# A change to a kernel

A Trainium2 kernel in Tile. Each change is traced through the code before it is run; then its result is given, and at the end why.

## The inputs

From the reference program:

~~~python
D_MODEL = 1024
BATCH = 1
SEQ = 512
DEPTH = 2
DA_HEADS = 4
DA_QK_DIM = 64
DA_V_DIM = 2 * DA_QK_DIM
DA_ROT_DIM = DA_QK_DIM // 4
ROPE_THETA = 500000.0
Q_BLOCK = 128
RET_HEADS = 4
RET_QK_DIM = 32
RET_V_DIM = 2 * RET_QK_DIM
RET_THETA = 10000.0
RET_CHUNK = 128
POOL_GROUPS = 4
POOL_DIM = 64
POOL_WINDOWS = (2, 4, 8, 16)
DA_WIDTH = DA_HEADS * DA_V_DIM
RET_WIDTH = RET_HEADS * RET_V_DIM
POOL_WIDTH = POOL_GROUPS * POOL_DIM
MIX_WIDTH = DA_WIDTH + RET_WIDTH + POOL_WIDTH
SPLIT_SIZES = (DA_HEADS * 2 * DA_QK_DIM, DA_HEADS * 2 * DA_QK_DIM, DA_WIDTH,
               RET_HEADS * RET_QK_DIM, RET_HEADS * RET_QK_DIM, RET_WIDTH, RET_WIDTH,
               POOL_WIDTH)
IN_WIDTH = 2560
D_FF = 2816
CONV_WIDTH = 3
EPS = 1e-6
kernel_name = "hymba_style_diffattn_retention_pool_hybrid"
_drawn_inputs = setup_inputs
def setup_inputs(seed: int = 0) -> dict:
    key = jax.random.key(seed)
    ks = jax.random.split(key, 24)
    f32 = jnp.float32
    def nrm(k, shape, scale):
        return jax.random.normal(k, shape, f32) * scale
    def gain(k, shape):
        return 1.0 + 0.05 * jax.random.normal(k, shape, f32)
    L = DEPTH
    return {
        "x": nrm(ks[0], (BATCH, SEQ, D_MODEL), 1.0),
        "norm_mix_pre": gain(ks[1], (L, D_MODEL)),
        "norm_mix_post": gain(ks[2], (L, D_MODEL)),
        "w_in": nrm(ks[3], (L, D_MODEL, IN_WIDTH), D_MODEL ** -0.5),
        "lambda_q1": nrm(ks[4], (L, DA_QK_DIM), 0.1),
        "lambda_k1": nrm(ks[5], (L, DA_QK_DIM), 0.1),
        "lambda_q2": nrm(ks[6], (L, DA_QK_DIM), 0.1),
        "lambda_k2": nrm(ks[7], (L, DA_QK_DIM), 0.1),
        "diff_subln": gain(ks[8], (L, DA_V_DIM)),
        "ret_norm": gain(ks[9], (L, RET_WIDTH)),
        "pool_w": nrm(ks[10], (L, POOL_GROUPS, POOL_DIM, POOL_DIM), POOL_DIM ** -0.5),
        "pool_scale": 0.5 + 0.1 * jax.random.normal(ks[11], (L, POOL_WIDTH), f32),
        "w_out": nrm(ks[12], (L, MIX_WIDTH, D_MODEL), MIX_WIDTH ** -0.5),
        "norm_mlp_pre": gain(ks[13], (L, D_MODEL)),
        "norm_mlp_post": gain(ks[14], (L, D_MODEL)),
        "w_up": nrm(ks[15], (L, D_MODEL, 2 * D_FF), D_MODEL ** -0.5),
        "conv_w": nrm(ks[16], (L, CONV_WIDTH, 2 * D_FF), CONV_WIDTH ** -0.5),
        "conv_b": nrm(ks[17], (L, 2 * D_FF), 0.02),
        "w_down": nrm(ks[18], (L, D_FF, D_MODEL), D_FF ** -0.5),
    }
def setup_inputs(seed=0):
    import zlib
    import numpy as np
    out = dict(_drawn_inputs(seed))
    spreads = {}
    factors = {}
    for name, (base, spread) in spreads.items():
        noise = np.random.default_rng([zlib.crc32(name.encode()), seed]).standard_normal(out[name].shape)
        drawn = base * np.exp(spread * noise) if base else spread * noise
        out[name] = __import__('jax').numpy.asarray(drawn.astype(out[name].dtype))
    for name, factor in factors.items():
        out[name] = (out[name] * factor).astype(out[name].dtype)
    return out
~~~

## The kernel

This version passes the check below.

~~~python
import math
from collections import deque
from contextlib import ExitStack
import numpy as np
import concourse.bass as bass
import concourse.tile as tile
from concourse import mybir
from concourse._compat import with_exitstack
F32 = mybir.dt.float32
F32R = mybir.dt.float32r
I32 = mybir.dt.int32
AF = mybir.ActivationFunctionType
ALU = mybir.AluOpType
AX = mybir.AxisListType
PSUM = bass.MemoryType.PSUM
ORDER = mybir.DependencyInfo(mybir.DependencyClass.NoSync, mybir.DependencyReason.SCHED_ONLY)
P = 128
D = 1024
S = 512
DEPTH = 2
NT = S // P
KC = D // P
DFF = 2816
NFF = DFF // P
NG = NFF // 2
HD = 4
EPS = 1e-6
RSQRT_MAGIC = float(0x5F3759DF - (1 << 23) - (1 << 31))
ROOT = 2.0 ** -14
NEG = -1.0e30
NW = 6
FILL = 2
PER_LAYER = 2256
WARM = 10
NRAW = 3
PLACE = {
    "Q": [98, 118, 140, 161],
    "K": [171, 186, 202, 220],
    "q": [89, 103, 114, 151],
    "k": [162, 181, 208, 220],
    "a": [
        [[152, 202], [208, 214], [221, 225], [191, 214]],
        [[240, 240], [250, 224], [262, 241], [270, 272]],
        [[283, 265], [301, 299], [313, 311], [306, 327]],
        [[310, 328], [351, 337], [374, 375], [385, 381]],
    ],
    "b": [[234, 235, 232, 242], [275, 278, 280, 287], [326, 334, 338, 320], [381, 385, 388, 418]],
    "c": [[241, 236, 242, 243], [282, 260, 284, 296], [330, 342, 326, 350], [386, 402, 397, 427]],
    "e": [264, 317, 373, 452],
    "rows": 404,
    "r1": [395, 431, 465, 513],
    "r2": [425, 439, 479, 523],
    "r3": [427, 445, 497, 531],
    "r4": [491, 500, 545, 553],
    "p": [536, 558],
    "h": [617, 653, 706, 727],
    "X": [24, 46, -85, -49],
}
def place(kind, *at):
    v = PLACE[kind]
    for i in at:
        v = v[i]
    return v
_CONST_PARTS = [
    ("ident", 128), ("mask", 128), ("decay", 512), ("xi", 128), ("zeta", 4), ("bm", 4),
    ("cosa", 32), ("sina", 32), ("cosr", 64), ("sinr", 64), ("cd", 1), ("winv", 2), ("fix", 32),
]
_CONST_AT = {}
_n = 0
for _k, _w in _CONST_PARTS:
    _CONST_AT[_k] = (_n, _n + _w)
    _n += _w
NCONST = _n
STRETCH = 64
up_to_lines = lambda n: -(-n // STRETCH) * STRETCH
_PAR_PARTS = [("gmix", 8), ("gmlp", 8), ("subln", 1), ("retn", 2), ("pools", 2), ("conv", 44 * 4), ("pw", 256)]
_PAR_AT = {}
_n = 0
for _k, _w in _PAR_PARTS:
    _PAR_AT[_k] = (_n, _n + _w)
    _n += _w
NPAR = _n
def _constants():
    c = np.zeros((P, NCONST), np.float32)
    def put(name, a):
        lo, hi = _CONST_AT[name]
        c[:, lo:hi] = np.asarray(a, np.float64).reshape(P, hi - lo).astype(np.float32)
    idx = np.arange(P)
    put("ident", np.eye(P))
    put("mask", np.where(idx[None, :] <= idx[:, None], 0.0, NEG))
    log_g = np.log(1.0 - 2.0 ** (-5.0 - np.arange(4)))
    diff = idx[None, :] - idx[:, None]
    dec = np.where(diff[:, None, :] >= 0, np.exp(np.maximum(diff, 0)[:, None, :] * log_g[None, :, None]), 0.0)
    kscale = 32.0 ** -0.5
    put("decay", dec * kscale)
    hd = idx // 32
    put("xi", np.exp((idx[None, :] + 1.0) * log_g[hd][:, None]))
    put("zeta", np.exp((P - 1.0 - idx[:, None]) * log_g[None, :]) * kscale)
    put("bm", (hd[:, None] == np.arange(4)[None, :]) * 1.0)
    put("cd", np.exp(P * log_g[hd])[:, None])
    pos = np.arange(S, dtype=np.float32)
    for name, rot, theta in (("a", 16, 500000.0), ("r", 32, 10000.0)):
        inv = np.float32(theta) ** (-np.arange(0, rot, 2, dtype=np.float32) / np.float32(rot))
        ang = (pos[:, None] * inv.astype(np.float32)[None, :]).astype(np.float32).astype(np.float64)
        half = rot // 2
        for f, fn in (("cos", np.cos), ("sin", np.sin)):
            t = fn(ang).reshape(NT, P, half).transpose(1, 0, 2)
            put(f + name, t)
    wins = np.array([[2, 4], [8, 16]])
    w_of = wins[:, idx // 64].T
    put("winv", 1.0 / w_of)
    t16 = np.arange(16)
    put("fix", w_of[:, :, None] / np.minimum(t16[None, None, :] + 1, w_of[:, :, None]))
    return c
@with_exitstack
def tile_trunk(ctx: ExitStack, tc: tile.TileContext, x, xt, win, wout, wup, wdown, gpost, par, lam, const, out):
    nc = tc.nc
    te, ve, se, ge, sy = nc.tensor, nc.vector, nc.scalar, nc.gpsimd, nc.sync
    one = ctx.enter_context(tc.tile_pool(name="one", bufs=1))
    wp = ctx.enter_context(tc.tile_pool(name="wp", bufs=1))
    rp = ctx.enter_context(tc.tile_pool(name="rp", bufs=NRAW))
    t4p = ctx.enter_context(tc.tile_pool(name="t4p", bufs=2))
    t2p = ctx.enter_context(tc.tile_pool(name="t2p", bufs=1))
    sp = ctx.enter_context(tc.tile_pool(name="sp", bufs=12))
    tiny = ctx.enter_context(tc.tile_pool(name="tiny", bufs=1))
    pp = ctx.enter_context(tc.tile_pool(name="pp", bufs=1, space=PSUM))
    uid = [0]
    def nm(s):
        uid[0] += 1
        return f"{s}_{uid[0]}"
    BUFS = {"m": 4, "s": 2, "b": 1, "o": 1}
    def bank(tag, shape=(P, 512)):
        return pp.tile(list(shape), F32, tag=tag, name=nm("ps_" + tag), bufs=BUFS[tag])
    ROLES = {"any": list(range(8)), "p0": [0, 1, 2], "p1": [3, 4], "aT": [5, 6], "on": [7], "g": [2]}
    turn = {r: 0 for r in ROLES}
    def t2(role="any", w=512):
        ring = ROLES[role]
        k = ring[turn[role] % len(ring)]
        turn[role] += 1
        return t2p.tile([P, w], F32, tag=f"t2_{k}", name=nm("t2"), padded_shape=[P, 512])
    def t4():
        return t4p.tile([P, D], F32, tag="t4", name=nm("t4"))
    def small(w):
        return sp.tile([P, w], F32, tag="sm", name=nm("sm"), padded_shape=[P, 16])
    def rot_tmp():
        return one.tile([P, 512], F32, tag="rt", name=nm("rt"))
    one.tile([P, STRETCH // 2], F32, tag="edge", name="edge")
    cst = one.tile([P, up_to_lines(NCONST)], F32, tag="cst", name="cst")
    def C(name):
        lo, hi = _CONST_AT[name]
        return cst[:, lo:hi]
    ident = C("ident")
    xs = one.tile([P, NT, D], F32, tag="xs", name="xs")
    ht = one.tile([P, KC, 2, S], F32R, tag="ht", name="ht")
    hth, htl = ht[:, :, 0, :], ht[:, :, 1, :]
    units = []
    for l in range(DEPTH):
        for s in range(5):
            for j in range(4):
                units.append((win[l, s, j], ("in", l, j)))
        for k in range(KC):
            units.append((wout[l, k], ("out", l, k)))
        for g in range(NG):
            for j in range(4):
                units.append((wup[l, g, j], ("up", l, j)))
        for k in range(NFF):
            units.append((wdown[l, k], ("down", l, k)))
    NU = len(units)
    raws, halves = {}, {}
    state = {"dma": 0, "split": 0, "free": NW, "space": [], "slot": -1}
    params = {}
    LAST3 = {"out": KC - 3, "down": NFF - 3}
    def free_space(tag, n):
        a = one.tile([P, 2 * n, D], F32R, tag=tag, name=nm("space"))
        state["space"] += [(a[:, 2 * i, :], a[:, 2 * i + 1, :]) for i in range(n)]
    def load_params(l, q):
        t = one.tile([P, up_to_lines(NPAR)], F32, tag="par", name=nm("par"))
        few = _PAR_AT["conv"][0]
        q.dma_start(t[:, 0:few], par[l][:, 0:few])
        params[l] = {k: t[:, lo:hi] for k, (lo, hi) in _PAR_AT.items()}
        params[l]["rest"] = (t[:, few:NPAR], par[l][:, few:])
    def derive_params(l):
        pr = params[l]
        sy.dma_start(*pr["rest"])
        lam_init = 0.8 - 0.6 * math.exp(-0.3 * l)
        ws = tiny.tile([P, 8], F32, tag="ws", name=nm("ws"), bufs=2)
        ve.tensor_scalar(ws[:, 0:4], pr["subln"].to_broadcast([P, 4]), (1.0 - lam_init) / ROOT, None, op0=ALU.mult)
        ve.tensor_scalar(ws[:, 4:6], pr["retn"], 0.5 / ROOT, None, op0=ALU.mult)
        ve.tensor_copy(ws[:, 6:8], pr["pools"])
        pr["ws"] = ws
        tmp = rot_tmp()
        lr, lp = tmp[:, 0:256], tmp[:, 256:384]
        sy.dma_start(lr, lam[l:l + 1, :].to_broadcast([P, 256]))
        lv = lr.rearrange("p (a b d) -> p a b d", a=2, b=2)
        ve.tensor_tensor(out=lp.rearrange("p (a d) -> p a d", a=2), in0=lv[:, :, 0, :], in1=lv[:, :, 1, :], op=ALU.mult)
        ls = small(2)
        ve.tensor_reduce(ls, lp.rearrange("p (a d) -> p a d", a=2), axis=AX.X, op=ALU.add)
        le = small(2)
        se.activation(le, ls, AF.Exp)
        nl = tiny.tile([P, 1], F32, tag="nl", name=nm("nl"), bufs=2)
        ve.tensor_tensor(out=nl, in0=le[:, 1:2], in1=le[:, 0:1], op=ALU.subtract)
        ve.tensor_scalar(nl, nl, -lam_init, None, op0=ALU.add)
        pr["nlam"] = nl
    def emit_dma():
        j = state["dma"]
        if j >= NU:
            return
        state["dma"] += 1
        r = rp.tile([P, D], F32, tag="raw", name=nm("raw"))
        sy.dma_start(r, units[j][0])
        raws[j] = r
    def emit_split():
        j = state["split"]
        if j >= NU:
            return False
        kind, l, i = units[j][1]
        if i >= LAST3.get(kind, NFF):
            if not state["space"]:
                return False
            h, lo = state["space"].pop(0)
        else:
            if state["free"] == 0:
                return False
            state["free"] -= 1
            k = state["slot"] = (state["slot"] + 1) % NW
            h, lo = (wp.tile([P, D], F32R, tag=f"w{n}{k}", name=nm("w" + n)) for n in "ab")
        state["split"] += 1
        r = raws.pop(j)
        if kind == "down":
            se.copy(h, r)
            ve.tensor_tensor(out=lo, in0=r, in1=h.bitcast(F32), op=ALU.subtract)
        else:
            pr = params[l]
            if kind == "out":
                cuts = [(h, lo, r, pr["ws"][:, i:i + 1])]
            else:
                g = pr["gmix" if kind == "in" else "gmlp"]
                cuts = [(x[:, 0:512], x[:, 512:D], r[:, c * 512:(c + 1) * 512], g[:, 2 * i + c:2 * i + c + 1]) for c, x in enumerate((h, lo))]
            for a, b, x, sc in cuts:
                se.activation(a, x, AF.Copy, scale=sc)
                ve.scalar_tensor_tensor(b, x, sc, a.bitcast(F32), op0=ALU.mult, op1=ALU.subtract)
        halves[j] = [h, lo] if kind in LAST3 else [(x[:, 0:512], x[:, 512:D]) for x in (h, lo)]
        emit_dma()
        return True
    pending = deque()
    def release(j):
        assert j in halves
        del halves[j]
        kind, l, i = units[j][1]
        if i < LAST3.get(kind, NFF):
            pending.append(2)
    def tick():
        for i in range(len(pending)):
            pending[i] -= 1
        while pending and pending[0] <= 0:
            pending.popleft()
            state["free"] += 1
        emit_split()
    now = [0.0]
    last_pe = [None]
    tasks = []
    done = set()
    def in_order(r):
        if last_pe[0] is not None:
            tc.add_manual_dep(r.ins, last_pe[0].ins.name, ORDER, reason="order of TensorE")
        last_pe[0] = r
    def mm(out, lhsT, rhs, **k):
        in_order(te.matmul(out, lhsT=lhsT, rhs=rhs, **k))
    def tr(out, in_):
        in_order(te.transpose(out, in_, ident))
    def task(gen):
        tasks.append([gen, 0, ()])
        resume(tasks[-1])
    def resume(tk):
        try:
            (l, *name), tk[2] = next(tk[0])
            tk[1] = place(*name) + l * PER_LAYER
        except StopIteration:
            tasks.remove(tk)
    class ahead:
        def __init__(self, n):
            self.n = n
        def __enter__(self):
            tc.cur_priority -= self.n
        def __exit__(self, *a):
            tc.cur_priority += self.n
    def serve(columns=0):
        now[0] += columns / 512
        while True:
            due = [tk for tk in tasks if tk[1] <= now[0] and all(n in done for n in tk[2])]
            if not due:
                return
            with ahead(300):
                resume(min(due, key=lambda tk: tk[1]))
    def until(*names):
        old = now[0]
        while not all(n in done for n in names):
            now[0] = min(tk[1] for tk in tasks if all(n in done for n in tk[2]))
            serve()
        now[0] = old
    def main(fn, u, *needs):
        until(*needs)
        while u not in halves:
            if not emit_split():
                until(units[u][1])
        fn()
        tick()
    def rsqrt(v, n, z=None):
        w = small(2 * n)
        z, t = w[:, 0:n] if z is None else z, w[:, n:2 * n]
        ve.tensor_scalar(z.bitcast(I32), v.bitcast(I32), -0.5, RSQRT_MAGIC, op0=ALU.mult, op1=ALU.add)
        for c in (3.0 / 4, 3.0 / 16, 3.0 / 1024):
            if n == 1:
                ve.tensor_scalar(t, z, z, v, op0=ALU.mult, op1=ALU.mult)
                ve.tensor_scalar(z, t, c, z, op0=ALU.subtract, op1=ALU.mult)
            else:
                ve.tensor_tensor(out=t, in0=z, in1=z, op=ALU.mult)
                ve.tensor_tensor(out=t, in0=t, in1=v, op=ALU.mult)
                ve.scalar_tensor_tensor(z, t, c, z, op0=ALU.subtract, op1=ALU.mult)
        return z
    SQ = ROOT * D ** -0.5
    def row_rsqrt(ss, z=None):
        v = small(1)
        ve.tensor_scalar(v, ss[:, 0:1], EPS * ROOT * ROOT, ss[:, 1:2], op0=ALU.add, op1=ALU.add)
        return rsqrt(v, 1, z)
    def head_rsqrt(ss, n, width):
        v = small(n)
        ve.tensor_scalar(v, ss, 1.0 / width, EPS, op0=ALU.mult, op1=ALU.add)
        return rsqrt(v, n)
    def norm_token(t):
        ss = small(2)
        h = t4()
        cut = [slice(0, 512), slice(512, D)]
        for i, c in enumerate(cut):
            se.activation(h[:, c], xs[:, t, c], AF.Square, scale=SQ, accum_out=ss[:, i:i + 1])
        r = row_rsqrt(ss)
        se.activation(h[:, cut[0]], xs[:, t, cut[0]], AF.Copy, scale=r)
        ve.tensor_scalar(h[:, cut[1]], xs[:, t, cut[1]], r, None, op0=ALU.mult)
        return h
    row = {}
    def row_factors(t):
        ss = small(2)
        for i in range(2):
            scr = t2()
            se.activation(scr, xs[:, t, i * 512:(i + 1) * 512], AF.Square, scale=SQ, accum_out=ss[:, i:i + 1])
        row[t] = tiny.tile([P, 1], F32, tag=f"row{t}", name=nm("row"))
        row_rsqrt(ss, row[t])
    def transpose_token(t, h, tags):
        for half in range(2):
            b = bank(tags[half])
            for c in range(4):
                kc = half * 4 + c
                tr(b[:, c * P:(c + 1) * P], h[:, kc * P:(kc + 1) * P])
            bv = b.rearrange("p (c q) -> p c q", c=4)
            dh = hth[:, half * 4:half * 4 + 4, t * P:(t + 1) * P]
            se.copy(dh, bv)
            ve.tensor_tensor(out=htl[:, half * 4:half * 4 + 4, t * P:(t + 1) * P], in0=bv, in1=dh.bitcast(F32), op=ALU.subtract)
    def finish_token(t, ys, gp):
        ss = small(2)
        yg = [t2(), t2()]
        for h in range(2):
            scr = t2()
            se.activation(scr, ys[h], AF.Square, scale=SQ, accum_out=ss[:, h:h + 1])
        for h in range(2):
            ve.tensor_tensor(out=yg[h], in0=ys[h], in1=gp[:, h * 512:(h + 1) * 512], op=ALU.mult)
        r = row_rsqrt(ss)
        for h in range(2):
            xh = xs[:, t, h * 512:(h + 1) * 512]
            ve.scalar_tensor_tensor(xh, yg[h], r, xh, op0=ALU.mult, op1=ALU.add)
    def load_gain(row):
        g = one.tile([P, D], F32, tag="gain", name=nm("gain"))
        se.dma_start(g, gpost[row:row + 1, :].to_broadcast([P, D]))
        return g
    def mm3(ps, lh, ll, rh, rl, start, stop, **k):
        mm(ps, lhsT=lh, rhs=rh, start=start, stop=False, **k)
        mm(ps, lhsT=lh, rhs=rl, start=False, stop=False, **k)
        mm(ps, lhsT=ll, rhs=rh, start=False, stop=stop, **k)
        serve(3 * rh.shape[1])
    def item_tok(ps, j, t, u, cs=(0, 1)):
        for c in cs:
            wh, wl = halves[u][c]
            kc = 2 * j + c
            sl = slice(t * P, (t + 1) * P)
            mm3(ps, hth[:, kc, sl], htl[:, kc, sl], wh, wl, start=(kc == 0), stop=(kc == KC - 1))
    def item_feat(ps, j, ft, u, a=0, b=S, first=True, **k):
        for c in range(2):
            wh, wl = halves[u][c]
            kc = 2 * j + c
            sl = slice(ft * P, (ft + 1) * P)
            mm3(ps[:, a:b], wh[:, sl], wl[:, sl], hth[:, kc, a:b], htl[:, kc, a:b], start=(kc == 0 and first), stop=(kc == KC - 1), **k)
    CHUNKS = {0: ("c1", range(0, 4)), 1: ("c2", range(4, 6)), 2: ("c3", range(6, 7)), 3: ("c4", range(7, 8))}
    def chunk_tiles(which):
        res = {}
        for w in which:
            tg, ks = CHUNKS[w]
            if w < 2:
                both = res[tg] = one.tile([P, len(ks), 2, S], F32R, tag=tg, name=nm(tg))
                th, tl = both[:, :, 0, :], both[:, :, 1, :]
            else:
                th, tl = (one.tile([P, 1, S], F32R, tag=tg + n, name=nm(tg + n)) for n in "hl")
            for c, k in enumerate(ks):
                res[k] = (th, tl, c)
        return res
    warm = t2()
    ve.memset(warm[:, 0:256], 0.0)
    xparts = {}
    def load_xt(j):
        xparts[j] = t4()
        sy.dma_start(xparts[j], xt[j])
    def split_xt(j):
        r = xparts.pop(j)
        for c in range(2):
            dh = hth[:, 2 * j + c, :]
            se.copy(dh, r[:, c * S:(c + 1) * S])
            ve.tensor_tensor(out=htl[:, 2 * j + c, :], in0=r[:, c * S:(c + 1) * S], in1=dh.bitcast(F32), op=ALU.subtract)
    raws[0] = rp.tile([P, D], F32, tag="raw", name=nm("raw"))
    xparts[0] = t4()
    state["dma"] = 1
    load_params(0, se)
    for c in (slice(0, S), slice(S, D)):
        sy.dma_start(raws[0][:, c], units[0][0][:, c])
        sy.dma_start(xparts[0][:, c], xt[0][:, c])
    se.activation(small(1), warm[:, 0:1], AF.Exp)
    load_xt(1)
    emit_dma()
    emit_dma()
    idle = bank("o")
    wz = warm.bitcast(mybir.dt.bfloat16)
    for _ in range(WARM):
        mm(idle, lhsT=wz[:, 0:P], rhs=wz[:, 0:512], start=True, stop=True)
    def load_x(t):
        sy.dma_start(xs[:, t, :], x[t * P:(t + 1) * P, :])
        done.add((0, "xT", t))
    split_xt(0)
    emit_split()
    load_xt(2)
    load_x(0)
    split_xt(1)
    emit_split()
    load_xt(3)
    sy.dma_start(cst[:, 0:NCONST], const)
    derive_params(0)
    load_x(1)
    split_xt(2)
    emit_split()
    row_factors(0)
    row_factors(1)
    load_x(2)
    split_xt(3)
    emit_split()
    load_x(3)
    unit = [0]
    q_order = (0, 1, 2, 3)
    for l in range(DEPTH):
        pr = params[l]
        u0 = unit[0]
        ks = one.tile([P, 4, 2, S], F32R, tag="U1", name=nm("ks"))
        vv = one.tile([P, NT, 512], F32, tag="U2", name=nm("vv"))
        vr = one.tile([P, NT, 256], F32, tag="U4", name=nm("vr"))
        sg = []
        rtok = [one.tile([P, 2, 256], F32, tag=f"c{3 + f}h", name=nm("rtok")) for f in range(2)]
        pooled = []
        mixc = chunk_tiles([0, 1])
        qh, ql = mixc[0][0:2], [[(mixc["c2"].rearrange("p a b s -> p (a b) s"), 0, 4)], [(one.tile([P, 2, S], F32R, tag="gain", name=nm("ql")), 0, 2)]]
        ql[1] += [(one.tile([P, 1, S], F32R, tag=f"c{3 + f}l", name=nm("ql")), 2 + f, 3 + f) for f in range(2)]
        for m, other in ((0, slice(64, 128)), (1, slice(0, 64))):
            for tl, _, _ in ql[m]:
                ge.memset(tl[other].bitcast(F32), 0.0)
        def rope(src, groups, width, half, cos, sin):
            v = src.rearrange("p (g d) -> p g d", d=width)
            rot = v[:, :, 0:2 * half].rearrange("p g (s e) -> p g s e", s=2)
            n = groups * 2 * half
            shp = [P, groups, 2, half]
            tmp = rot_tmp()
            ct, st = tmp[:, 0:n], tmp[:, 256:256 + n]
            cv = ct.rearrange("p (g s e) -> p g s e", g=groups, s=2)
            sv = st.rearrange("p (g s e) -> p g s e", g=groups, s=2)
            cb = cos.unsqueeze(1).unsqueeze(1).to_broadcast(shp)
            sb = sin.unsqueeze(1).unsqueeze(1).to_broadcast(shp)
            ve.tensor_tensor(out=cv, in0=rot, in1=cb, op=ALU.mult)
            ve.tensor_tensor(out=sv, in0=rot, in1=sb, op=ALU.mult)
            ve.tensor_tensor(out=v[:, :, 0:half], in0=cv[:, :, 0, :], in1=sv[:, :, 1, :], op=ALU.subtract)
            ve.tensor_tensor(out=v[:, :, half:2 * half], in0=cv[:, :, 1, :], in1=sv[:, :, 0, :], op=ALU.add)
        cosa = C("cosa").rearrange("p (t e) -> p t e", t=NT)
        sina = C("sina").rearrange("p (t e) -> p t e", t=NT)
        cosr = C("cosr").rearrange("p (t e) -> p t e", t=NT)
        sinr = C("sinr").rearrange("p (t e) -> p t e", t=NT)
        turned_in = []
        def qk_done(ps, t, split):
            kind, n = ("k", t) if split is k_split else ("q", q_order.index(t))
            if len(turned_in) >= (2 if l else 3):
                until(turned_in[-2 if l else -3])
            turned_in.append((l, kind, t))
            tok = t4()[:, 0:512]
            se.activation(tok, ps, AF.Copy, scale=row[t])
            rope(tok, 8, 64, 8, cosa[:, t, :], sina[:, t, :])
            def turned():
                yield (l, kind if l else kind.upper(), n), ()
                b = bank("b")
                for h in range(4):
                    tr(b[:, h * P:(h + 1) * P], tok[:, h * P:(h + 1) * P])
                split(b.rearrange("p (h q) -> p h q", h=4), slice(t * P, (t + 1) * P))
                done.add((l, kind, t))
            task(turned())
        LO, HI = slice(0, 64), slice(64, 128)
        def q_split(bv, sl):
            for m, r in ((0, LO), (1, HI)):
                se.activation(qh[m][r, :, sl], bv[r], AF.Copy, scale=0.125)
            for m, r in ((0, LO), (1, HI)):
                for tl, a, b in ql[m]:
                    ve.scalar_tensor_tensor(tl[r, :, sl], bv[r, a:b], 0.125, qh[m][r, a:b, sl].bitcast(F32), op0=ALU.mult, op1=ALU.subtract)
            for m, r, o in ((0, LO, HI), (1, HI, LO)):
                se.copy(qh[m][o, :, sl], qh[m][r, :, sl])
        def k_split(bv, sl):
            for m, r, o in ((0, LO, HI), (1, HI, LO)):
                se.copy(ks[r, :, m, sl], bv[r])
                ve.tensor_tensor(out=ks[o, :, m, sl], in0=bv[r], in1=ks[r, :, m, sl].bitcast(F32), op=ALU.subtract)
        def v_done(ps, t):
            se.activation(vv[:, t, :], ps, AF.Copy, scale=row[t])
            done.add((l, "v", t))
        def r_done(ps, t):
            tok = rtok[t // 2][:, t % 2, :]
            se.activation(tok, ps[:, 0:256], AF.Copy, scale=row[t])
            pv = ps[:, 256:512].rearrange("p (h d) -> p h d", h=4)
            mu = small(4)
            ve.tensor_reduce(mu, pv, axis=AX.X, op=ALU.add)
            ve.tensor_scalar(mu, mu, row[t], 1.0 / 64, op0=ALU.mult, op1=ALU.mult)
            ve.scalar_tensor_tensor(vr[:, t, :].rearrange("p (h d) -> p h d", h=4), pv, row[t], mu.unsqueeze(2).to_broadcast([P, 4, 64]),
                                    op0=ALU.mult, op1=ALU.subtract)
            rope(tok, 8, 32, 16, cosr[:, t, :], sinr[:, t, :])
            done.add((l, "r", t))
            if t == NT - 1:
                task(row_line())
        rows = []
        def row_line():
            yield (l, "rows"), ()
            b = bank("b")
            for t in range(NT):
                tr(b[:, t * P:(t + 1) * P], row[t].to_broadcast([P, P]))
            rows.append(rot_tmp())
            se.copy(rows[0], b)
            done.add((l, "rows"))
        def gu_done(ps, ft):
            until((l, "rows"), (l, "a", 4 * NT - 1))
            if not sg:
                sg.append(one.tile([P, 2, S], F32, tag="gain", name=nm("sg")))
                pooled.extend(one.tile([P, S], F32, tag=f"c{3 + f}l", name=nm("pooled")) for f in range(2))
            if ft < 2:
                u, g = t2("g"), sg[0][:, ft, :]
                ve.tensor_tensor(out=u, in0=ps, in1=rows[0], op=ALU.mult)
                se.activation(g, u, AF.Tanh, scale=0.5)
                ve.scalar_tensor_tensor(g, g, 1.0, u, op0=ALU.add, op1=ALU.mult)
                done.add((l, "g", ft))
            else:
                ve.tensor_tensor(out=pooled[ft - 2], in0=ps, in1=rows[0], op=ALU.mult)
                task(pool(ft - 2))
        pa, aT_of, o_of, den = {}, {}, {}, {}
        def unit_a(h, i, m):
            n = (i + 1) * P
            if h == 0 and m == 0:
                den[i] = tiny.tile([P, 4, 2], F32, tag="den", name=nm("den"), bufs=3)
            sums, top = den[i][:, h, :], small(1)
            sb = bank("s")
            w, sl = max(n, 256), slice(i * P, (i + 1) * P)
            low = next(tl[:, h - a, sl] for tl, a, b in ql[m] if a <= h < b)
            mm(sb[:, 0:w], lhsT=qh[m][:, h, sl], rhs=ks[:, h, m, 0:w], start=True, stop=False)
            mm(sb[:, 0:w], lhsT=low, rhs=ks[:, h, m, 0:w], start=False, stop=True)
            ve.tensor_tensor(out=sb[:, n - P:n], in0=sb[:, n - P:n], in1=C("mask"), op=ALU.add)
            ve.tensor_reduce(top, sb[:, 0:n], axis=AX.X, op=ALU.max, negate=True)
            p = t2(f"p{m}")
            se.activation(p[:, 0:n], sb[:, 0:n], AF.Exp, bias=top, accum_out=sums[:, m:m + 1])
            if m == 0:
                pa[h, i] = p
                return
            rt = small(2)
            ve.reciprocal(rt[:, 0:1], sums[:, 1:2])
            ve.scalar_tensor_tensor(rt[:, 1:2], rt[:, 0:1], pr["nlam"], sums[:, 0:1], op0=ALU.mult, op1=ALU.mult)
            ve.scalar_tensor_tensor(pa[h, i][:, 0:n], p[:, 0:n], rt[:, 1:2], pa[h, i][:, 0:n], op0=ALU.mult, op1=ALU.add)
        def unit_b(h, i):
            n = (i + 1) * P
            a = pa.pop((h, i))
            b = bank("b")
            for k in range(i + 1):
                tr(b[:, k * P:(k + 1) * P], a[:, k * P:(k + 1) * P])
            aT = t2("aT")
            se.copy(aT[:, 0:n], b[:, 0:n])
            aT_of[h, i] = aT
        def unit_c(h, i):
            aT = aT_of.pop((h, i))
            if h == 0:
                o_of[i] = bank("o")
            o = o_of[i]
            for k in range(i + 1):
                mm(o[:, h * P:(h + 1) * P], lhsT=aT[:, k * P:(k + 1) * P], rhs=vv[:, k, h * P:(h + 1) * P],
                          start=(k == 0), stop=(k == i))
            if h == 3:
                v, e, s0 = small(4), small(4), den.pop(i)[:, :, 0]
                ve.scalar_tensor_tensor(e, s0, EPS, s0, op0=ALU.mult, op1=ALU.mult)
                sq = t2("p1")
                for k in range(4):
                    sl = slice(k * P, (k + 1) * P)
                    se.activation(sq[:, sl], o[:, sl], AF.Square, scale=P ** -0.5, accum_out=v[:, k:k + 1])
                ve.tensor_tensor(out=v, in0=v, in1=e, op=ALU.add)
                r = rsqrt(v, 4)
                on = t2("on")
                ve.tensor_tensor(out=on.rearrange("p (h d) -> p h d", h=4), in0=o.rearrange("p (h d) -> p h d", h=4),
                                 in1=r.unsqueeze(2).to_broadcast([P, 4, P]), op=ALU.mult)
                o_of[i] = on
        def to_mix(b, kc0, n, i):
            bv = b[:, 0:n * P].rearrange("p (c q) -> p c q", c=n)
            th, tl, _ = mixc[kc0]
            dh = th[:, 0:n, i * P:(i + 1) * P]
            se.copy(dh, bv)
            ve.tensor_tensor(out=tl[:, 0:n, i * P:(i + 1) * P], in0=bv, in1=dh.bitcast(F32), op=ALU.subtract)
        def unit_e(i):
            on = o_of.pop(i)
            b = bank("b")
            for h in range(4):
                tr(b[:, h * P:(h + 1) * P], on[:, h * P:(h + 1) * P])
            to_mix(b, 0, 4, i)
        ret = {}
        st_bd = [None]
        on_of = {}
        def ret_1(c):
            tok = rtok[c // 2][:, c % 2, :]
            b = bank("b")
            tr(b[:, 0:P], tok[:, 0:P])
            tr(b[:, P:2 * P], tok[:, P:2 * P])
            w = t4()
            qe, kq, kz = w[:, 0:512], w[:, 512:768], w[:, 768:896]
            ge.memset(qe, 0.0)
            zeta = C("zeta").unsqueeze(2).to_broadcast([P, 4, 32])
            ve.tensor_tensor(out=kz.rearrange("p (h d) -> p h d", h=4), in0=tok[:, 128:256].rearrange("p (h d) -> p h d", h=4), in1=zeta, op=ALU.mult)
            for h in range(4):
                sl = slice(32 * h, 32 * h + 32)
                se.copy(qe[sl, h * P:(h + 1) * P], b[sl, 0:P])
            ve.tensor_copy(kq[:, 0:P], b[:, P:2 * P])
            ve.tensor_tensor(out=kq[:, P:2 * P], in0=b[:, 0:P], in1=C("xi"), op=ALU.mult)
            ret[c] = (qe, kq, kz)
        def ret_2(c):
            qe, kq, kz = ret[c]
            b = bank("b")
            mm(b, lhsT=kq[:, 0:P], rhs=qe, start=True, stop=True)
            ve.tensor_tensor(out=qe, in0=b, in1=C("decay"), op=ALU.mult)
        def ret_3(c):
            ind, kq, kz = ret.pop(c)
            b = bank("b")
            if c > 0:
                mm(b[:, 0:256], lhsT=kq[:, P:2 * P], rhs=st_bd[0], start=True, stop=False, skip_group_check=True)
            for h in range(4):
                mm(b[:, 64 * h:64 * h + 64], lhsT=ind[:, h * P:(h + 1) * P], rhs=vr[:, c, 64 * h:64 * h + 64],
                          start=(c == 0), stop=True, skip_group_check=True)
            if c < NT - 1:
                bu = bank("s")
                mm(bu[:, 0:256], lhsT=kz, rhs=vr[:, c, :], start=True, stop=True)
                ns = one.tile([P, 256], F32, tag="state", name=nm("state"), bufs=2)
                bm = C("bm").unsqueeze(2).to_broadcast([P, 4, 64])
                ve.tensor_tensor(out=ns.rearrange("p (h d) -> p h d", h=4), in0=bu[:, 0:256].rearrange("p (h d) -> p h d", h=4), in1=bm, op=ALU.mult)
                if c > 0:
                    ve.scalar_tensor_tensor(ns, st_bd[0], C("cd"), ns, op0=ALU.mult, op1=ALU.add)
                st_bd[0] = ns
            oc = rtok[c // 2][:, c % 2, :]
            ov = oc.rearrange("p (h d) -> p h d", h=4)
            se.copy(oc, b[:, 0:256])
            sq = t2("p1", 256)
            se.activation(sq, oc, AF.Square)
            ss = small(4)
            ve.tensor_reduce(ss, sq.rearrange("p (h d) -> p h d", h=4), axis=AX.X, op=ALU.add)
            r = head_rsqrt(ss, 4, 64)
            ve.tensor_tensor(out=ov, in0=ov, in1=r.unsqueeze(2).to_broadcast([P, 4, 64]), op=ALU.mult)
            on_of[c] = oc
        def ret_4(c):
            oc = on_of.pop(c)
            b = bank("b")
            for f in range(2):
                tr(b[:, f * P:(f + 1) * P], oc[:, f * P:(f + 1) * P])
            tmp = t2("p1", 256)
            tv = tmp.rearrange("p (f q) -> p f q", f=2)
            sl = slice(c * P, (c + 1) * P)
            ve.tensor_tensor(out=tv, in0=b[:, 0:256].rearrange("p (f q) -> p f q", f=2), in1=sg[0][:, :, sl], op=ALU.mult)
            th, tl, _ = mixc[4]
            dh = th[:, :, sl]
            se.copy(dh, tv)
            ve.tensor_tensor(out=tl[:, :, sl], in0=tv, in1=dh.bitcast(F32), op=ALU.subtract)
        def pool_f(f):
            u = pooled[f]
            a, b2 = t2("p0"), t2("p0")
            def window(dst, src, lag, sl=slice(0, P)):
                ve.tensor_copy(dst[sl, 0:lag], src[sl, 0:lag])
                ve.tensor_tensor(out=dst[sl, lag:S], in0=src[sl, lag:S], in1=src[sl, 0:S - lag], op=ALU.add)
            window(a, u, 1)
            if f == 1:
                window(b2, a, 2)
                window(a, b2, 4)
            window(b2, a, 8 if f else 2, slice(64, 128))
            se.copy(b2[0:64, :], a[0:64, :])
            ve.tensor_tensor(out=b2[:, 0:16], in0=b2[:, 0:16], in1=C("fix")[:, 16 * f:16 * f + 16], op=ALU.mult)
            ve.scalar_tensor_tensor(u, b2, C("winv")[:, f:f + 1], u, op0=ALU.mult, op1=ALU.subtract)
        def pool_mm(f):
            b = bank("b")
            mm(b, lhsT=pr["pw"][:, f * P:(f + 1) * P], rhs=pooled[f], start=True, stop=True)
            mixc.update(chunk_tiles([2 + f]))
            dh, dl, _ = mixc[6 + f]
            se.copy(dh[:, 0, :], b)
            ve.tensor_tensor(out=dl[:, 0, :], in0=b, in1=dh[:, 0, :].bitcast(F32), op=ALU.subtract)
        heads = [(h, i) for i in range(NT) for h in range(4)]
        def scores():
            for n, (h, i) in enumerate(heads):
                for m in range(2):
                    yield (l, "a", i, h, m), (*[(l, x, t) for x in "qk" for t in range(max(i, 1) + 1)], *[(l, "b", n - 3)] * (n >= 3 and m == 0))
                    unit_a(h, i, m)
                done.add((l, "a", n))
            free_space("U1", 2)
            done.update((("out", l, 5), ("out", l, 6)))
        def turns():
            for n, (h, i) in enumerate(heads):
                yield (l, "b", i, h), ((l, "a", n), *[(l, "c", n - 2)] * (n >= 2))
                unit_b(h, i)
                done.add((l, "b", n))
        def values():
            for n, (h, i) in enumerate(heads):
                yield (l, "c", i, h), ((l, "b", n), *[(l, "v", t) for t in range(i + 1)], *[(l, "e", i - 1)] * (h == 3 and i > 0))
                unit_c(h, i)
                done.add((l, "c", n))
                if h == 3:
                    done.add((l, "o", i))
            free_space("U2", 1)
            done.add(("out", l, 7))
        def outputs():
            for i in range(NT):
                yield (l, "e", i), ((l, "o", i),)
                unit_e(i)
                done.add((l, "e", i))
        def retention(c):
            yield (l, "r1", c), ((l, "r", c), *[(l, "r3", c - 2)] * (c >= 2), *[(l, "r1", c - 1)] * (c >= 1))
            ret_1(c)
            done.add((l, "r1", c))
            yield (l, "r2", c), ()
            ret_2(c)
            yield (l, "r3", c), [(l, "r3", c - 1)] * (c >= 1)
            ret_3(c)
            done.add((l, "r3", c))
            yield (l, "r4", c), ((l, "g", 0), (l, "g", 1), (l, "a", 4 * c + 3))
            ret_4(c)
            done.add((l, "r4", c))
        def pool(f):
            pool_f(f)
            yield (l, "p", f), ()
            pool_mm(f)
            done.add((l, "p", f))
        dones = [lambda ps, t: qk_done(ps, t, q_split), lambda ps, t: qk_done(ps, t, k_split), v_done, r_done, gu_done]
        banks = {}
        def in_item(s, j, t, rel, *cs):
            if (s, t) not in banks:
                banks[s, t] = bank("m")
            u = u0 + 4 * s + j
            (item_feat if s == 4 else item_tok)(banks[s, t], j, t, u, *cs)
            if rel:
                release(u)
            if j == 3:
                with ahead(300):
                    dones[s](banks.pop((s, t)), t)
        for s in range(5):
            od = q_order if s == 0 else range(NT)
            plan = [(j, t) for ts in (od[0:2], od[2:4]) for j in range(4) for t in ts]
            if s == 0 and l:
                plan = [(j, t) for t in od for j in range(4)]
            elif s == 0:
                plan = [(0, t, (c,)) for c in range(2) for t in od] + [(1, t) for t in od] + [(j, t) for t in od for j in (2, 3)]
            for n, (j, t, *cs) in enumerate(plan):
                if t not in row and j == 2:
                    row_factors(t)
                main(lambda: in_item(s, j, t, all(x[0] != j for x in plan[n + 1:]), *cs), u0 + 4 * s + j,
                     *[(l, "xT", x) for x in ((t,) if s < 4 else range(NT))])
            if s == 1:
                for gen in (turns(), values(), outputs(), scores()):
                    task(gen)
            if s == 3:
                for c in range(NT):
                    task(retention(c))
        unit[0] += 20
        def project(kn, lhs, plan, tags, u0, gain, needs, then, hook=None):
            ys = {}
            gp = None
            def item(k, t, cols, rel):
                if t not in ys:
                    ys[t] = [bank(tg) for tg in tags[t]]
                lh, ll = lhs(k, t)
                wh, wl = halves[u0 + k]
                for a, w, first in ((lh, wh, True), (lh, wl, False), (ll, wh, False)):
                    for h in cols:
                        mm(ys[t][h], lhsT=a, rhs=w[:, h * 512:(h + 1) * 512],
                           start=(k == 0 and first), stop=(k == kn - 1 and w is wh and a is ll))
                    serve(512 * len(cols))
                if rel:
                    release(u0 + k)
            for n, (k, t, *cols) in enumerate(plan):
                if hook is not None:
                    hook(k)
                if k == kn - 1 and gp is None:
                    gp = gain()
                main(lambda: item(k, t, cols or (0, 1), all(x[0] != k for x in plan[n + 1:])), u0 + k, *needs(k, t))
                if k == kn - 1 and cols != [0]:
                    with ahead(300):
                        finish_token(t, ys[t], gp)
                        then(t, tags[t])
        def store(t, tags):
            for q, h in ((sy, 0), (se, 512)):
                q.dma_start(out[t * P:(t + 1) * P, h:h + 512], xs[:, t, h:h + 512])
        def next_mlp(t, tags):
            hn = norm_token(t)
            def turned():
                yield (l, "h", t), ()
                transpose_token(t, hn, tags)
                done.add((l, "hT", t))
            task(turned())
        def next_mixer(t, tags, l=l + 1):
            def turned():
                yield (l, "X", t), ()
                transpose_token(t, xs[:, t, :], tags)
                row_factors(t)
                done.add((l, "xT", t))
            task(turned())
        def mix_lhs(k, t):
            a, b, c = mixc[k]
            return a[:, c, t * P:(t + 1) * P], b[:, c, t * P:(t + 1) * P]
        plan = [(k, t) for k in range(KC) for t in (0, 1)] + [(k, t) for t in (2, 3) for k in range(KC)]
        def mixed(k, t):
            if k == 0 and t == 2:
                return (l, "e", NT - 1), (l, "r4", NT - 1), (l, "p", 0), (l, "p", 1)
            return ((l, "e", t) if k < 4 else (l, "r4", t) if k < 6 else (l, "p", k - 6),)
        project(KC, mix_lhs, plan, {0: ("m", "m"), 1: ("m", "m"), 2: ("s", "s"), 3: ("b", "o")},
                unit[0], lambda: load_gain(2 * l), mixed, next_mlp)
        state["space"] = []
        unit[0] += KC
        gain2 = load_gain(2 * l + 1)
        conv = pr["conv"].rearrange("p (f c) -> p f c", c=4)
        later = [one.tile([P, n, S], F32, tag=tg, name=nm("act")) for tg, n in (("U1", 8), ("U2", 4), ("U4", 2))]
        act32_of = {}
        for tl in later:
            for c in range(tl.shape[1]):
                act32_of[KC + len(act32_of)] = tl[:, c, :]
        def act32(k):
            return act32_of[k]
        slots = chunk_tiles(range(4))
        gates = {}
        def conv_f(ps, f):
            acc = t2()
            se.activation(acc, ps, AF.Identity, bias=conv[:, f, 3:4], scale=conv[:, f, 2:3])
            ve.scalar_tensor_tensor(acc[:, 1:S], ps[:, 0:S - 1], conv[:, f, 1:2], acc[:, 1:S], op0=ALU.mult, op1=ALU.add)
            ve.scalar_tensor_tensor(acc[:, 2:S], ps[:, 0:S - 2], conv[:, f, 0:1], acc[:, 2:S], op0=ALU.mult, op1=ALU.add)
            return acc
        def up_done(ps, g, ft):
            if ft < 2:
                acc = conv_f(ps, 2 * g + ft)
                se.activation(acc, acc, AF.Gelu_apprx_tanh)
                gates[2 * g + ft] = acc
            else:
                k = 2 * g + ft - 2
                acc = conv_f(ps, NFF + k)
                gt = gates.pop(k)
                if k < KC:
                    ve.tensor_tensor(out=acc, in0=acc, in1=gt, op=ALU.mult)
                    ah, al, c = slots[k]
                    se.copy(ah[:, c, :], acc)
                    ve.tensor_tensor(out=al[:, c, :], in0=acc, in1=ah[:, c, :].bitcast(F32), op=ALU.subtract)
                else:
                    ve.tensor_tensor(out=act32(k), in0=acc, in1=gt, op=ALU.mult)
        u0 = unit[0]
        bks = {}
        def up_item(g, j, ft, a, b):
            tags = ["m"] * 4 if g % 2 == 0 else ["s", "s", "b", "o"]
            fresh = (g, ft) not in bks
            if fresh:
                bks[g, ft] = bank(tags[ft])
            u = u0 + 4 * g + j
            k = dict(skip_group_check=True) if g == 1 and ft < 2 else {}
            item_feat(bks[g, ft], j, ft, u, a, b, fresh or not k, **k)
            if b == S and ft == 3:
                release(u)
            if b == S and j == 3:
                up_done(bks.pop((g, ft)), g, ft)
        HALF = S // 2
        items = [(0, j, ft, 0, HALF) for j in range(4) for ft in range(4)]
        items += [(1, j, ft, 0, HALF) for j in range(FILL) for ft in range(2)]
        items += [(0, j, ft, HALF, S) for j in range(4) for ft in range(4)]
        items += [(1, j, ft, HALF if j < FILL and ft < 2 else 0, S) for j in range(4) for ft in range(4)]
        items += [(g, j, ft, 0, S) for g in range(2, NG) for j in range(4) for ft in range(4)]
        for it in items:
            need = range(0, 2) if it[4] == HALF and it[0] == 0 else range(0, 3) if it[4] == HALF else range(NT)
            main(lambda: up_item(*it), u0 + 4 * it[0] + it[1], *[(l, "hT", t) for t in need])
        unit[0] += 4 * NG
        if l + 1 < DEPTH:
            load_params(l + 1, se)
            derive_params(l + 1)
        split_at = set()
        def prep_act(k):
            if k in slots or k >= NFF:
                return
            dst = (hth, htl, k - KC) if k < 2 * KC else slots[k - 2 * KC]
            src = act32(k)
            se.copy(dst[0][:, dst[2], :], src)
            ve.tensor_tensor(out=dst[1][:, dst[2], :], in0=src, in1=dst[0][:, dst[2], :].bitcast(F32), op=ALU.subtract)
            slots[k] = dst
        def hook(k):
            if k >= 2 and k not in split_at:
                split_at.add(k)
                prep_act(KC + 2 * (k - 2))
                prep_act(KC + 2 * (k - 2) + 1)
                if k == 9:
                    free_space("U1", 2)
                    free_space("U2", 1)
        def act_lhs(k, t):
            a, b, c = slots[k]
            return a[:, c, t * P:(t + 1) * P], b[:, c, t * P:(t + 1) * P]
        q_order = (2, 3, 0, 1)
        plan = [(k, t) for pair in ((0, 1), (2, 3)) for k in range(2) for t in pair]
        plan += [(k, t) for k in range(2, NFF - 7) for t in range(NT)]
        plan += [(k, t) for t in q_order[:3] for k in range(NFF - 7, NFF)]
        plan += [(k, q_order[3], h) for h in range(2) for k in range(NFF - 7, NFF)]
        project(NFF, act_lhs, plan, {0: ("s", "s"), 1: ("b", "o"), 2: ("m", "m"), 3: ("m", "m")},
                unit[0], lambda: gain2, lambda k, t: (), store if l == DEPTH - 1 else next_mixer, hook)
        state["space"] = []
        unit[0] += NFF
def kernel(**inputs):
    import numpy as _np
    import concourse.bacc as _bacc
    import concourse.tile as _tile
    from concourse import mybir as _mybir
    from concourse.bass_utils import run_bass_kernel_spmd as _run
    a = {k: _np.asarray(v) for k, v in inputs.items()}
    L = DEPTH
    cols = lambda v: v.reshape(L, -1, P).transpose(0, 2, 1)
    conv = _np.concatenate([a["conv_w"], a["conv_b"][:, None, :]], axis=1)
    conv = conv.reshape(L, 4, 2 * NFF, P).transpose(0, 3, 2, 1).reshape(L, P, 8 * NFF)
    pw = _np.zeros((L, P, 256), _np.float32)
    for g in range(4):
        r, f = g % 2, g // 2
        pw[:, 64 * r:64 * r + 64, 128 * f + 64 * r:128 * f + 64 * r + 64] = a["pool_w"][:, g]
    lam = _np.concatenate([a["lambda_q1"], a["lambda_k1"], a["lambda_q2"], a["lambda_k2"]], axis=-1)
    par = _np.concatenate([
        cols(a["norm_mix_pre"]), cols(a["norm_mlp_pre"]), a["diff_subln"][:, :, None],
        cols(a["ret_norm"]), cols(a["pool_scale"]), conv, pw], axis=-1)
    win = a["w_in"].reshape(L, 4, 2, P, 5, 512).transpose(0, 4, 1, 3, 2, 5).reshape(L, 5, 4, P, D)
    wup = a["w_up"].reshape(L, 4, 2, P, 2, NG, 256).transpose(0, 5, 1, 3, 2, 4, 6).reshape(L, NG, 4, P, D)
    gpost = _np.stack([a["norm_mix_post"], a["norm_mlp_post"]], axis=1).reshape(2 * L, D)
    feed = {
        "x": a["x"].reshape(S, D), "xt": a["x"].reshape(S, 4, 2, P).transpose(1, 3, 2, 0).reshape(4, P, D),
        "win": win, "wout": a["w_out"].reshape(L, KC, P, D), "wup": wup, "wdown": a["w_down"].reshape(L, NFF, P, D),
        "gpost": gpost, "par": par, "lam": lam, "cst": _constants(),
    }
    nc = _bacc.Bacc("TRN2", target_bir_lowering=False, num_devices=1)
    arrays, args = {}, []
    for name, v in feed.items():
        v = _np.ascontiguousarray(v)
        arrays[f"in_{name}"] = v
        args.append(nc.dram_tensor(f"in_{name}", v.shape, _mybir.dt.from_np(v.dtype), kind="ExternalInput").ap())
    args.append(nc.dram_tensor("out_0", (S, D), _mybir.dt.float32, kind="ExternalOutput").ap())
    with _tile.TileContext(nc) as tc:
        tile_trunk(tc, *args)
    r = _run(nc, [arrays], core_ids=[0])
    return r.results[0]["out_0"].reshape(1, S, D)
~~~

## The check

Each version is built for the chip and then run in the instruction-level simulator with its race detector on. The run must end, and the outputs must be finite and agree with the reference within bounds. A version can fail by a data race, a semaphore race, a deadlock, NaN or inf, wrong values, a read of memory that it has not written, or a refusal by the build. The simulator fills memory that was never written with NaN and refuses most reads of bytes that still belong to an earlier tile. Tile gives a tile its slot at its first write; tiles of one tag take their slots in the order in which the code first writes them, while other ready work may be reordered; a deadlock over slots is found when the kernel is built. The race detector takes semaphore waits and drains, with what follows from them, as order. Queue order serves between TensorE's matmuls and transposes, except in the row-tile case below; on another engine it does not order a compute instruction's write after an earlier compute instruction's read, whatever the distance. It also counts as data races, when nothing orders them, two engines on one PSUM bank and 32-partition quadrant, reads included; two matmuls from different row tiles of one tiling mode into one bank and quadrant; and two Pool instructions in which different Q7 cores both read or both write the same 16 partitions, the cores being counted from each operand's start partition. A wait on an engine's compute instruction covers its earlier compute instructions. Most reads of SBUF or PSUM bytes last written under another tensor's name are refused, padding included.

## Change 1, to the kernel above

~~~diff
--- before.py
+++ after.py
@@ -128,9 +128,17 @@
     def nm(s):
         uid[0] += 1
         return f"{s}_{uid[0]}"
-    BUFS = {"m": 4, "s": 2, "b": 1, "o": 1}
-    def bank(tag, shape=(P, 512)):
-        return pp.tile(list(shape), F32, tag=tag, name=nm("ps_" + tag), bufs=BUFS[tag])
+    BANKS = {"m": (0, 1, 2), "s": (4, 5), "b": (6, 3), "o": (7,)}
+    took = dict.fromkeys(BANKS, 0)
+    def bank(role, shape=(P, 512)):
+        k = role
+        if role in BANKS:
+            k = BANKS[role][took[role] % len(BANKS[role])]
+            took[role] += 1
+        return pp.tile(list(shape), F32, tag=f"bank{k}", name=nm(f"ps_{role}"), bufs=1)
+    OUT_BANKS = {0: (4, 5), 1: (1, 2), 2: (0, 7), 3: (6, 3)}
+    DOWN_BANKS = {0: (0, 7), 1: (6, 3), 2: (4, 5), 3: (1, 2)}
+    UP_BANKS = ((4, 5, 1, 2), (0, 7, 6, 3))
     ROLES = {"any": list(range(8)), "p0": [0, 1, 2], "p1": [3, 4], "aT": [5, 6], "on": [7], "g": [2]}
     turn = {r: 0 for r in ROLES}
     def t2(role="any", w=512):
@@ -651,7 +659,7 @@
                 mm(b[:, 64 * h:64 * h + 64], lhsT=ind[:, h * P:(h + 1) * P], rhs=vr[:, c, 64 * h:64 * h + 64],
                           start=(c == 0), stop=True, skip_group_check=True)
             if c < NT - 1:
-                bu = bank("s")
+                bu = bank("b")
                 mm(bu[:, 0:256], lhsT=kz, rhs=vr[:, c, :], start=True, stop=True)
                 ns = one.tile([P, 256], F32, tag="state", name=nm("state"), bufs=2)
                 bm = C("bm").unsqueeze(2).to_broadcast([P, 4, 64])
@@ -752,7 +760,7 @@
         banks = {}
         def in_item(s, j, t, rel, *cs):
             if (s, t) not in banks:
-                banks[s, t] = bank("m")
+                banks[s, t] = bank("m" if s else ((4, 5, 1, 2) if l else (0, 1, 2, 3))[q_order.index(t)])
             u = u0 + 4 * s + j
             (item_feat if s == 4 else item_tok)(banks[s, t], j, t, u, *cs)
             if rel:
@@ -829,7 +837,7 @@
             if k == 0 and t == 2:
                 return (l, "e", NT - 1), (l, "r4", NT - 1), (l, "p", 0), (l, "p", 1)
             return ((l, "e", t) if k < 4 else (l, "r4", t) if k < 6 else (l, "p", k - 6),)
-        project(KC, mix_lhs, plan, {0: ("m", "m"), 1: ("m", "m"), 2: ("s", "s"), 3: ("b", "o")},
+        project(KC, mix_lhs, plan, OUT_BANKS,
                 unit[0], lambda: load_gain(2 * l), mixed, next_mlp)
         state["space"] = []
         unit[0] += KC
@@ -869,7 +877,7 @@
         u0 = unit[0]
         bks = {}
         def up_item(g, j, ft, a, b):
-            tags = ["m"] * 4 if g % 2 == 0 else ["s", "s", "b", "o"]
+            tags = UP_BANKS[g % 2]
             fresh = (g, ft) not in bks
             if fresh:
                 bks[g, ft] = bank(tags[ft])
@@ -918,7 +926,7 @@
         plan += [(k, t) for k in range(2, NFF - 7) for t in range(NT)]
         plan += [(k, t) for t in q_order[:3] for k in range(NFF - 7, NFF)]
         plan += [(k, q_order[3], h) for h in range(2) for k in range(NFF - 7, NFF)]
-        project(NFF, act_lhs, plan, {0: ("s", "s"), 1: ("b", "o"), 2: ("m", "m"), 3: ("m", "m")},
+        project(NFF, act_lhs, plan, DOWN_BANKS,
                 unit[0], lambda: gain2, lambda k, t: (), store if l == DEPTH - 1 else next_mixer, hook)
         state["space"] = []
         unit[0] += NFF
~~~

### Trace

1. The hunks, in order.
 - Hunk 1: `BUFS` and the four PSUM tags give way to eight tags `bank0`..`bank7`, each `bufs=1`, shape [128, 512] fp32. Roles rotate: "m" over (0, 1, 2), "s" over (4, 5), "b" over (6, 3), "o" on 7. An integer argument names a bank directly. Three tables are added: `OUT_BANKS`, `DOWN_BANKS`, `UP_BANKS`.
 - Hunk 2: `bu` in `ret_3` moves from role "s" to role "b".
 - Hunk 3: `in_item` with s = 0 takes banks (0, 1, 2, 3) in layer 0 and (4, 5, 1, 2) in layer 1; s ≥ 1 takes "m".
 - Hunk 4: the out projection takes `OUT_BANKS`.
 - Hunk 5: `up_item` takes `UP_BANKS[g % 2]`.
 - Hunk 6: the down projection takes `DOWN_BANKS`.

2. Space and names. Eight tags × one slot × 2 KiB is 16 KiB a partition. The Trainium skill, "PSUM — Partial Sum Buffer", gives eight banks of 2 KiB, so the total fits exactly, as 4+2+1+1 did. For an integer role `role in BANKS` is false and `k = role`. The operands keep their engines and shapes. No refusal arises from hunk 1 itself.

3. Hunk 3, layer 0, s = 0. `q_order = (0, 1, 2, 3)`, so token t accumulates in `bank{t}`; call these tiles ps0..ps3. Tag `bank3` is also the second entry of `"b": (6, 3)`. The plan is `(0, t, (c,))` for 8 items, `(1, t)` for 4 items, then `(j, t) for t in od for j in (2, 3)`. Each `mm3` ends in `serve(3 * 512)`, which adds 3 to `now`. Four tokens × 8 chunks × 3 gives `now` = 96 at the end of s = 0. The tokens finish at 60, 72, 84 and 96. The warm-up matmuls do not call `serve`. `PLACE["Q"]` is [98, 118, 140, 161], so no `turned` task comes due by the clock inside s = 0.

4. The reader of each ps tile is in `qk_done`: `tok = t4()[:, 0:512]`, then `se.activation(tok, ps, AF.Copy, scale=row[t])`. That activation is the only read of ps and the first write of tok. `t4p` has `bufs=2` with the single tag "t4", so two tok tiles can be live. The four `xparts` tiles on that tag are consumed by `split_xt` beforehand, and `row_factors` uses `t2`. A tok tile's last readers are the four `tr(b[...], tok[...])` in `turned`.

5. The trips of `qk_done` in layer 0, with the guard `len(turned_in) >= 3`.
 - t = 0: length 0. tok0 takes a slot, and task Q0 is placed at 98.
 - t = 1: length 1. tok1 takes the second slot, and Q1 is placed at 118.
 - t = 2: length 2, so no `until`. tok2 needs a slot, and Q2 is placed at 140.
 - t = 3: length 3, so `until(turned_in[-3])` names (0, "q", 0). `now` is set to the least place, 98, and only Q0 runs. Then tok3 is traced, and Q3 is placed at 161.

6. The banks the transposes take. Before Q0 the only role call is `idle = bank("o")`; the s = 0 banks are integers and leave `took` alone. So `took["b"]` is 0 at Q0, giving `bank6`, which is free. Q0's transposes run and release tok0. Tiles of one tag are first written in code order, so tok2 takes that slot. The two "t4" slots now hold tok1 and tok2, and tok3 has none.

7. The next `bank("b")`. In s = 1 the plan opens tokens 0 and 1 on "m", that is `bank0` and `bank1`, both released by the activations into tok0 and tok1. `now` climbs from 96 by 3, and at 120 Q1 (118) is due. The attention tasks are created only after s = 1, so no other `bank("b")` call intervenes. `took["b"]` is 1, and `BANKS["b"][1]` is 3. Q1's transposes are the first writes of a new tile on tag `bank3`, `bufs=1`.

8. Is `bank3` free by then? The chain:
 - Q1's `tr` needs the slot of `bank3`, which ps3 holds.
 - ps3 is released after `se.activation(tok, ps, ...)` for t = 3.
 - That activation is tok3's first write and needs a "t4" slot.
 - One slot is tok1's, released only after Q1's `tr`, the start of the chain.
 - The other is tok2's, released after Q2's `tr`. Q2 takes `bank6`, which is free, but it is traced after Q1, and `tr` goes through `in_order`, whose `tc.add_manual_dep(r.ins, last_pe[0].ins.name, ORDER, ...)` ties each TensorE instruction to the one before. Q2 cannot pass Q1.
 Both exits lead back to Q1's transposes, so the cycle is closed.

9. Comparison with the code before the change. There Q1 wrote the "b" tag, released by `q_split` of Q0, which depends on no "t4" slot. Q1 released tok1, tok3 took its slot, and ps3 gave back its "m" slot well before token 2 of s = 1 opened at `now` = 144. The late drain of ps3 was harmless only because the transposes had a bank of their own. The guard `until(turned_in[-3])` allows three tok tiles to be pending against two slots, and the diff leaves it as it was.

10. Could reordering break the cycle? Letting tok3 precede tok2 is excluded by the first-write order within tag "t4". Letting Q1's tile take `bank3` before ps3 is excluded in the same way within tag `bank3`; ps3's first matmul is the fourth item of the plan. No tile of another tag frees either resource. The cycle holds on every schedule.

11. Hunk 2. In `ret_3`, `b = bank("b")` and `bu = bank("b")` are consecutive calls, so they land on 6 and 3 in one order or the other. `b` is read later by `se.copy(oc, b[:, 0:256])` and `bu` by VectorE, in distinct banks. `bu` is written with `start=True` over columns 0:256, the columns read. Sound.

12. Hunk 4. Tokens 0 and 1 open (4, 5) and (1, 2). `gu_done` has already run `until(..., (l, "a", 4 * NT - 1))`, so every score tile on 4 and 5 is traced earlier, and hunk 2 removes the other user of "s". Token 2 opens (0, 7) and token 3 opens (6, 3) after `mixed` has required ("e", 3), ("r4", 3) and both pools, the last users of "b"; ("e", 3) itself needs `(l, "o", 3)`, which is added after `unit_c` has made the last use of "o". The four pairs are disjoint.

13. Hunks 5 and 6. Group 0 takes (4, 5, 1, 2), the banks of tokens 0 and 1, after their `hT`. The fill of group 1 takes (0, 7), token 2's pair, after `need = range(0, 3)`; (6, 3) opens after all four. The last group, g = 10, is even, so the down projection begins on (0, 7) and (6, 3), the idle set. Layer 1 with s = 0 starts on 4 and 5, the pair of token 2, first in `q_order`, and does not place a ps tile on a "b" bank. These lines show no fault; layer 1 was followed no further.

14. Weighing. One fault is found: the slot cycle of step 8, between tag `bank3` and tag "t4", through `in_order`. It stands in the first projection of layer 0, is certain on every schedule, and precedes all places in steps 11 to 13. A deadlock over slots is found when the kernel is built, so nothing is expected to reach the simulator. The forecast is a deadlock.

Verdict before the run: it deadlocks (chance of passing: 3 in 100).

### Result

The version deadlocked.

~~~text
DeadlockException: Deadlock detected!
Tile par_728_4204 (needed by I-4205, InstDMACopy from kernel.py::187) is waiting for a slot of tag 'par' of pool 'one' (bufs=1); all of that tag's slots are held by par_4_87.
Tile ps_b_96_477 (needed by I-478, InstMatmult from kernel.py::278) is waiting for a slot of tag 'bank3' of pool 'pp' (bufs=1); all of that tag's slots are held by ps_3_60_258.
Tile wa_105_574 (needed by I-576, InstActivation from kernel.py::248) is waiting for a slot of tag 'wa4' of pool 'wp' (bufs=1); all of that tag's slots are held by wa_52_234.
Tile wb_106_575 (needed by I-578, InstActivation from kernel.py::248) is waiting for a slot of tag 'wb4' of pool 'wp' (bufs=1); all of that tag's slots are held by wb_53_235.
Tile t4_86_428 (needed by I-429, InstActivation from kernel.py::503) is waiting for a slot of tag 't4' of pool 't4p' (bufs=2); all of that tag's slots are held by t4_69_345, t4_77_380.
Tile raw_107_580 (needed by I-581, InstDMACopy from kernel.py::218) is waiting for a slot of tag 'raw' of pool 'rp' (bufs=3); all of that tag's slots are held by raw_66_318, raw_90_441, raw_94_456.
Tile wa_109_603 (needed by I-605, InstActivation from kernel.py::248) is waiting for a slot of tag 'wa5' of pool 'wp' (bufs=1); all of that tag's slots are held by wa_56_246.
Tile wb_110_604 (needed by I-607, InstActivation from kernel.py::248) is waiting for a slot of tag 'wb5' of pool 'wp' (bufs=1); all of that tag's slots are held by wb_57_247.
Tile wa_115_639 (needed by I-641, InstActivation from kernel.py::248) is waiting for a slot of tag 'wa0' of pool 'wp' (bufs=1); all of that tag's slots are held by wa_61_280.
Tile wb_116_640 (needed by I-643, InstActivation from kernel.py::248) is waiting for a slot of tag 'wb0' of pool 'wp' (bufs=1); all of that tag's slots are held by wb_62_281.
If the tiles on a line above must be live at the same time, raise bufs= for their tag or give some of them another tag.
  line 967, in kernel: with _tile.TileContext(nc) as tc:
~~~

## Trying a fix

Steps 3 to 8 found it: `ps_b_96_477` waits on `bank3`, held by `ps_3_60_258`, whose draining copy into `t4_86_428` waits on `t4_69_345` and `t4_77_380`. The fault is index 3 in the layer 0 tuple; token 3 needs a bank outside "b" whose next user follows these transposes.

~~~diff
--- before.py
+++ after.py
@@ -761,5 +761,5 @@
         def in_item(s, j, t, rel, *cs):
             if (s, t) not in banks:
-                banks[s, t] = bank("m" if s else ((4, 5, 1, 2) if l else (0, 1, 2, 3))[q_order.index(t)])
+                banks[s, t] = bank("m" if s else ((4, 5, 1, 2) if l else (0, 1, 2, 4))[q_order.index(t)])
             u = u0 + 4 * s + j
             (item_feat if s == 4 else item_tok)(banks[s, t], j, t, u, *cs)
~~~

Q1 finds `bank3` unused, frees its `t4` slot, and token 3 can leave `bank4` before the first score takes it after s = 1. The three-bank "m" ring is the remaining risk: in s = 1, token 3 reuses token 0's `bank0`, whose drain needs Q2, due at 141 and so traced before that reuse beyond 144. All eight banks still fit. Hidden faults in later phases remain possible, but the hand count of their places shows none. Chance of passing: 87 in 100.

The patched version passed the check.

The pass confirms that moving token 3's accumulator to `bank4` cures the fault for the check, and that no later slot wait deadlocks; the patched version was not run on a chip. It adds no wait by hand and keeps the eight tags. It gives up only the use of `bank3` for that accumulator. `bank5`, also idle until the scores, was another choice in the same tuple. No hunk was tested alone.

## Why change 1 failed

The deciding rule is the check's own: a tile takes its slot at its first write, in code order within a tag, and a deadlock over slots is found when the kernel is built. Before the change these lines were protected by tag "b", which no s = 0 accumulator shared, although the guard already allowed three pending `tok` tiles.

On a chip. The build stops while the instructions are being ordered, so no program exists and nothing reaches a chip.

The trace in hindsight. Step 8 decided it, with the counts of steps 3 and 5 to 7; these hold. The build of the failing version stopped at this cycle, so that run says nothing on steps 11 to 13. The patched version passed with the lines of those steps unchanged, which agrees with their finding of no fault. Step 13 did not follow layer 1 beyond s = 0, and no count of places for that part is printed, so the words of the fix on a hand count say too much there. For that part only the pass speaks, and only for the check.

To carry over. When PSUM tags are merged so that a long-lived accumulator shares a one-slot tag with a rotating role, follow the accumulator's reader to the slot it must itself obtain. Check whether that slot is freed only by an instruction that waits for the shared bank or is ordered behind one that does, as a TensorE transpose is here.
